# A change to a kernel

A Trainium2 kernel in Tile. Each change is traced through the code before it is run; then its result is given, and at the end why.

## The inputs

From the reference program:

~~~python
D_MODEL = 2048
BATCH = 1
SEQ = 512
DEPTH = 2
HEAD_DIM = 128
RET_HEADS = 6
RET_W = RET_HEADS * HEAD_DIM
RET_CHUNK = 128
DIFF_HEADS = 4
DIFF_QK = HEAD_DIM // 2
DIFF_W = DIFF_HEADS * HEAD_DIM
Q_BLOCK = 128
LRU_W = 768
LRU_BLOCKS = 8
LRU_BW = LRU_W // LRU_BLOCKS
CONV_W = 4
LRU_C = 8.0
D_MIX = RET_W + DIFF_W + LRU_W
SPLIT_SIZES = (RET_W, RET_W, RET_W, RET_W,
               DIFF_W, DIFF_W, DIFF_W, DIFF_W,
               LRU_W, LRU_W)
D_IN = sum(SPLIT_SIZES)
ROPE_THETA = 10000.0
EPS = 1e-6
kernel_name = "hybrid_retention_diffattn_rglru_block"
_drawn_inputs = setup_inputs
def setup_inputs(seed: int = 0) -> dict:
    key = jax.random.key(seed)
    ks = jax.random.split(key, 20)
    f32 = jnp.float32
    x = jax.random.normal(ks[0], (BATCH, SEQ, D_MODEL), f32)
    positions = jnp.broadcast_to(jnp.arange(SEQ, dtype=jnp.int32), (BATCH, SEQ))
    pre_norm_g = 1.0 + 0.05 * jax.random.normal(ks[1], (DEPTH, D_MODEL), f32)
    w_in = jax.random.normal(ks[2], (DEPTH, D_MODEL, D_IN), f32) * (D_MODEL ** -0.5)
    diff_lambda_q1 = 0.1 * jax.random.normal(ks[3], (DEPTH, DIFF_QK), f32)
    diff_lambda_k1 = 0.1 * jax.random.normal(ks[4], (DEPTH, DIFF_QK), f32)
    diff_lambda_q2 = 0.1 * jax.random.normal(ks[5], (DEPTH, DIFF_QK), f32)
    diff_lambda_k2 = 0.1 * jax.random.normal(ks[6], (DEPTH, DIFF_QK), f32)
    diff_subln_g = 1.0 + 0.05 * jax.random.normal(ks[7], (DEPTH, HEAD_DIM), f32)
    lru_conv_w = jax.random.normal(ks[8], (DEPTH, CONV_W, LRU_W), f32) * (CONV_W ** -0.5)
    lru_conv_b = 0.01 * jax.random.normal(ks[9], (DEPTH, LRU_W), f32)
    lru_wa = jax.random.normal(ks[10], (DEPTH, LRU_BLOCKS, LRU_BW, LRU_BW), f32) * (LRU_BW ** -0.5)
    lru_ba = 0.01 * jax.random.normal(ks[11], (DEPTH, LRU_W), f32)
    lru_wx = jax.random.normal(ks[12], (DEPTH, LRU_BLOCKS, LRU_BW, LRU_BW), f32) * (LRU_BW ** -0.5)
    lru_bx = 0.01 * jax.random.normal(ks[13], (DEPTH, LRU_W), f32)
    u = jax.random.uniform(ks[14], (DEPTH, LRU_W), f32, minval=0.9, maxval=0.999)
    s = u ** (1.0 / LRU_C)
    lru_lambda = jnp.log(s) - jnp.log1p(-s)
    w_out = jax.random.normal(ks[15], (DEPTH, D_MIX, D_MODEL), f32) * (D_MIX ** -0.5)
    post_norm_g = 1.0 + 0.05 * jax.random.normal(ks[16], (DEPTH, D_MODEL), f32)
    return {"x": x, "positions": positions, "pre_norm_g": pre_norm_g, "w_in": w_in,
            "diff_lambda_q1": diff_lambda_q1, "diff_lambda_k1": diff_lambda_k1,
            "diff_lambda_q2": diff_lambda_q2, "diff_lambda_k2": diff_lambda_k2,
            "diff_subln_g": diff_subln_g, "lru_conv_w": lru_conv_w, "lru_conv_b": lru_conv_b,
            "lru_wa": lru_wa, "lru_ba": lru_ba, "lru_wx": lru_wx, "lru_bx": lru_bx,
            "lru_lambda": lru_lambda, "w_out": w_out, "post_norm_g": post_norm_g}
def setup_inputs(seed=0):
    import zlib
    import numpy as np
    out = dict(_drawn_inputs(seed))
    spreads = {}
    factors = {'lru_ba': 49.682, 'lru_bx': 29.224}
    for name, (base, spread) in spreads.items():
        noise = np.random.default_rng([zlib.crc32(name.encode()), seed]).standard_normal(out[name].shape)
        drawn = base * np.exp(spread * noise) if base else spread * noise
        out[name] = __import__('jax').numpy.asarray(drawn.astype(out[name].dtype))
    for name, factor in factors.items():
        out[name] = (out[name] * factor).astype(out[name].dtype)
    return out
~~~

## The kernel

This version passes the check below. Parts that the changes do not touch are left out, as marked.

~~~python
import math
from collections import deque
from contextlib import ExitStack
from fractions import Fraction
import numpy as np
import concourse.bass as bass
import concourse.tile as tile
from concourse import mybir
from concourse._compat import with_exitstack
F32 = mybir.dt.float32
F32R = mybir.dt.float32r
I32 = mybir.dt.int32
AF = mybir.ActivationFunctionType
ALU = mybir.AluOpType
AX = mybir.AxisListType
PSUM = bass.MemoryType.PSUM
DRAM = bass.MemoryType.DRAM
P = 128
DM = 2048
S = 512
DEPTH = 2
NK = DM // P
NT = S // P
D_IN = 6656
RET_H = 6
DIFF_H = 4
LRU_W = 768
LRU_T = LRU_W // P
BW = 96
EPS = 1e-6
NU = 77
WBUFS = 3
C_RQ, C_RV, C_RG, C_DQ, C_DK, C_DV, C_DG, C_LX = 0, 1536, 2304, 3072, 3584, 4096, 4608, 5120
PP_G, PP_CW, PP_CB, PP_BA, PP_BX, PP_LAM, PP_SUB, PP_N = 0, 16, 40, 46, 52, 58, 64, 65
CP_INV, CP_SGN, CP_KW, CP_KD, CP_G1, CP_G2, CP_N = 0, 1, 2, 8, 14, 20, 26
CM_ID, CM_RET, CM_DIFF, CM_N = 0, 128, 256, 768
GATE_PAIRS = [(0, 0), (1, 0), (0, 1), (1, 1), (2, 1), (1, 2), (2, 2)]
_INV_RET = [
# ... lines 39 to 47 left out
_INV_DIFF = [
# ... lines 49 to 52 left out
]
def _pieces(scale, bits, count):
    rest = Fraction(62831853071795864769252867665590057683943387987502, 10 ** 49) * scale
    unit = Fraction(2) ** int(rest).bit_length()
    out = []
    for _ in range(count):
        unit /= 2 ** bits
        q = rest // unit * unit
        rest -= q
        out.append(float(q))
    return out
class Pass:
    def __init__(self, form, wsrc, c0, kts, banks, act, evac, defer=False):
        self.form, self.wsrc, self.c0, self.kts = form, wsrc, c0, kts
        self.banks, self.act, self.evac, self.defer = banks, act, evac, defer
@with_exitstack
def tile_hybrid_trunk(ctx, tc, x, pos, ppar, lamqk, w_in, gw, w_out, postg, cp, cm, out):
    nc = tc.nc
    V, A, G, T = nc.vector, nc.scalar, nc.gpsimd, nc.tensor
    const = ctx.enter_context(tc.tile_pool(name="const", bufs=1))
    up = ctx.enter_context(tc.tile_pool(name="up", bufs=NU))
    wp = ctx.enter_context(tc.tile_pool(name="wp", bufs=WBUFS))
    tp = ctx.enter_context(tc.tile_pool(name="tp", bufs=8))
    pb = ctx.enter_context(tc.tile_pool(name="pb", bufs=4, space=PSUM))
    pm = ctx.enter_context(tc.tile_pool(name="pm", bufs=3, space=PSUM))
    pa = ctx.enter_context(tc.tile_pool(name="pa", bufs=1, space=PSUM))
    dp = ctx.enter_context(tc.tile_pool(name="dp", bufs=1, space=DRAM))
    uid = [0]
    def nm(s):
        uid[0] += 1
        return f"{s}_{uid[0]}"
    def U(s, dt=F32):
        return up.tile([P, S], dt, tag="u", name=nm(s))
    def tiny(s, n):
        t = tp.tile([P, 32], F32, tag="tiny", name=nm(s))
        return t[:, :n]
    def SM(s):
        return pm.tile([P, S], F32, tag="sm", name=nm(s))
    x2 = x.rearrange("b s d -> (b s) d")
    out2 = out.rearrange("b s d -> (b s) d")
    xs = dp.tile([S, DM], F32, name="xs")
    cmt = const.tile([P, CM_N], F32, name="cmt")
    cpt = const.tile([P, CP_N], F32, name="cpt")
    nc.sync.dma_start(cmt[:, :256], cm[:, :256])
    ident = cmt[:, CM_ID:CM_ID + P]
    mret = cmt[:, CM_RET:CM_RET + P]
    pp = []
    for l in range(DEPTH):
        pp.append(const.tile([P, PP_N], F32, name=f"pp{l}"))
    nc.sync.dma_start(pp[0], ppar[0])
    mhalf = const.tile([P, 8], F32, name="mhalf")
# ... lines 104 to 108 left out
    def load_chunk(i):
        p, c = chunk_list[i]
        k0 = p.kts[2 * c]
        raw = wp.tile([P, 2, S], F32, tag="raw", name=nm("raw"))
        nc.sync.dma_start(raw, p.wsrc[k0 * P:(k0 + 2) * P, p.c0:p.c0 + S].rearrange("(k p) c -> p k c", p=P))
        hi = wp.tile([P, 2, S], F32R, tag="whi", name=nm("whi"))
        A.copy(hi, raw)
        lo = wp.tile([P, 2, S], F32R, tag="wlo", name=nm("wlo"))
        V.tensor_tensor(lo, raw, hi, op=ALU.subtract)
        chunk_tiles[i] = (hi, lo)
    def ensure(i):
        while loaded[0] <= min(i, len(chunk_list) - 1):
            load_chunk(loaded[0])
            loaded[0] += 1
    side = deque()
    def pump(n=1):
        for _ in range(n):
            for g in list(side)[:2]:
                try:
                    next(g)
                except StopIteration:
                    side.remove(g)
    def drain():
        while side:
            pump()
    cbase = [0]
    def run_pass(p):
        nb = len(p.banks)
        ps = {b: pb.tile([P, S], F32, tag="big", name=nm("big")) for b in p.banks}
        nch = len(p.kts) // 2
        base = cbase[0]
        cbase[0] += nch
        cnt = {b: 0 for b in p.banks}
        total = len(p.kts) * 3
        def mm(c, b):
            hi, lo = chunk_tiles[base + c]
            for kk in range(2):
                ah, al = p.act[p.kts[2 * c + kk]]
                for wt, at in ((hi, ah), (hi, al), (lo, ah)):
                    if p.form == "A":
                        lhsT, rhs = wt[:, kk, b * P:(b + 1) * P], at
                    else:
                        lhsT, rhs = at[:, b * P:(b + 1) * P], wt[:, kk, :]
                    T.matmul(ps[b], lhsT=lhsT, rhs=rhs, start=(cnt[b] == 0), stop=(cnt[b] == total - 1))
                    cnt[b] += 1
            if cnt[b] == total:
                p.evac(b, ps[b])
        order = []
        rest = 0
        if p.defer:
            for c in range(2):
                order += [(c, b) for b in p.banks[:-1]]
            for c in range(2):
                order.append((c, p.banks[-1]))
            rest = 2
        for c in range(rest, nch - 2):
            order += [(c, b) for b in p.banks]
        for b in p.banks:
            order += [(nch - 2, b), (nch - 1, b)]
        for n, (c, b) in enumerate(order):
            ensure(base + max(c, n // nb) + 2)
            mm(c, b)
            if n % 2 == 1:
                pump()
        for c in range(nch):
            del chunk_tiles[base + c]
    cos_r = const.tile([P, S], F32, name="cos_r")
    sin_r = const.tile([P, S], F32, name="sin_r")
    cos_d = const.tile([P, S], F32, name="cos_d")
    sin_d = const.tile([P, S], F32, name="sin_d")
    magic = 12582912.0
    def tables():
        pi_ = U("posi", I32)
        nc.sync.dma_start(pi_, pos.rearrange("b s -> (b s)").partition_broadcast(P))
        nc.sync.dma_start(cpt, cp)
        nc.sync.dma_start(cmt[:, 256:], cm[:, 256:])
        nc.sync.dma_start(pp[1], ppar[1])
        r = U("ang")
        V.tensor_copy(r, pi_)
        V.tensor_scalar(r, r, cpt[:, CP_INV:CP_INV + 1], None, op0=ALU.mult)
        yield
        tau = 2.0 * math.pi
        def turns(src, unit):
            k = U("turn")
            V.tensor_scalar(k, src, 1.0 / unit, magic, op0=ALU.mult, op1=ALU.add)
            V.tensor_scalar(k, k, -magic, None, op0=ALU.add)
            return k
        def take(k, piece):
            V.scalar_tensor_tensor(r, k, -piece, r, op0=ALU.mult, op1=ALU.add)
        pA = _pieces(32768, 10, 6)
        pB = _pieces(1, 8, 6)
        pC = _pieces(1, 16, 3)
        k1 = turns(r, tau * 32768)
        take(k1, pA[0])
        take(k1, pA[1])
        yield
        k2 = turns(r, tau)
        take(k2, pB[0])
        take(k2, pB[1])
        take(k1, pA[2])
        yield
        k3 = turns(r, tau)
        take(k3, pC[0])
        take(k2, pB[2])
        take(k1, pA[3])
        yield
        k4 = turns(r, tau)
        take(k4, pC[0])
        take(k4, pC[1])
        take(k3, pC[1])
        yield
        for k, q in ((k2, pB[3]), (k1, pA[4]), (k2, pB[4]), (k1, pA[5]), (k2, pB[5]), (k3, pC[2]), (k4, pC[2])):
            take(k, q)
        lim = 3.1415925
        V.tensor_scalar(r, r, lim, -lim, op0=ALU.min, op1=ALU.max)
        yield
        rc = U("rc")
        V.scalar_tensor_tensor(rc, r, -1.0, r, op0=ALU.mult, op1=ALU.max)
        V.tensor_scalar(rc, rc, -1.0, math.pi / 2, op0=ALU.mult, op1=ALU.add)
        yield
        A.activation(sin_r[0:64, :], r[0:64, :], AF.Sin)
        A.activation(sin_r[64:128, :], r[0:64, :], AF.Sin, scale=-1.0)
        A.activation(cos_r[0:64, :], rc[0:64, :], AF.Sin)
        A.activation(cos_r[64:128, :], rc[0:64, :], AF.Sin)
        yield
        sg = cpt[64:128, CP_SGN:CP_SGN + 1]
        A.activation(sin_d[0:64, :], r[64:128, :], AF.Sin, scale=sg)
        A.activation(sin_d[64:128, :], r[64:128, :], AF.Sin, scale=sg)
        A.activation(cos_d[0:64, :], rc[64:128, :], AF.Sin)
        A.activation(cos_d[64:128, :], rc[64:128, :], AF.Sin)
        yield
    ssx = const.tile([P, NT, 4], F32, name="ssx")
    ssy = const.tile([P, NT, 4], F32, name="ssy")
    rstd = const.tile([P, NT], F32, name="rstd")
    junk = const.tile([P, S], F32, name="junk")
    lamneg = const.tile([P, DEPTH], F32, name="lamneg")
    lruc = const.tile([P, DEPTH, LRU_T], F32, name="lruc")
    subg = const.tile([P, DEPTH], F32, name="subg")
    def rsqrt_mean(dst, src, n, w):
        t = tiny("ms", w)
        V.tensor_scalar(t, src, 1.0 / n, EPS, op0=ALU.mult, op1=ALU.add)
        G.tensor_tensor(dst, t, mhalf[:, :w], op=ALU.pow)
    def layer_params(l):
        lam_init = 0.8 - 0.6 * math.exp(-0.3 * l)
        lq = U("lq")
        nc.sync.dma_start(lq[:, :256], lamqk[l].partition_broadcast(P))
        d = tiny("dots", 2)
        for j in range(2):
            V.tensor_tensor(lq[:, 256 + 64 * j:320 + 64 * j], lq[:, 128 * j:128 * j + 64],
                            lq[:, 128 * j + 64:128 * j + 128], op=ALU.mult)
            V.tensor_reduce(d[:, j:j + 1], lq[:, 256 + 64 * j:320 + 64 * j], op=ALU.add, axis=AX.X)
        yield
        two = tiny("two", 8)
        V.memset(two, 2.0)
        log2e = 1.4426950408889634
        V.tensor_scalar(d, d, log2e, None, op0=ALU.mult)
        e = tiny("e", 2)
        G.tensor_tensor(e, two[:, :2], d, op=ALU.pow)
        yield
        V.tensor_tensor(lamneg[:, l:l + 1], e[:, 1:2], e[:, 0:1], op=ALU.subtract)
        V.tensor_scalar(lamneg[:, l:l + 1], lamneg[:, l:l + 1], -lam_init, None, op0=ALU.add)
        V.tensor_scalar(subg[:, l:l + 1], pp[l][:, PP_SUB:PP_SUB + 1], 1.0 - lam_init, None, op0=ALU.mult)
        lam = pp[l][:, PP_LAM:PP_LAM + LRU_T]
        na = tiny("na", LRU_T)
        V.tensor_scalar(na, lam, -1.0, None, op0=ALU.mult)
        V.tensor_tensor(na, na, lam, op=ALU.min)
        V.tensor_scalar(na, na, log2e, None, op0=ALU.mult)
        u = tiny("u", LRU_T)
        G.tensor_tensor(u, two[:, :LRU_T], na, op=ALU.pow)
        yield
        den = tiny("den", LRU_T)
        V.tensor_scalar(den, u, 2.0, None, op0=ALU.add)
        V.reciprocal(den, den)
        V.tensor_tensor(u, u, den, op=ALU.mult)
        s2 = tiny("s2", LRU_T)
        V.tensor_tensor(s2, u, u, op=ALU.mult)
        acc = tiny("acc", LRU_T)
        V.tensor_scalar(acc, s2, 1.0 / 19, 1.0 / 17, op0=ALU.mult, op1=ALU.add)
        for n in (15, 13, 11, 9, 7, 5, 3, 1):
            V.tensor_tensor(acc, acc, s2, op=ALU.mult)
            V.tensor_scalar(acc, acc, 1.0 / n, None, op0=ALU.add)
        V.tensor_tensor(acc, acc, u, op=ALU.mult)
        mn = tiny("mn", LRU_T)
        V.tensor_scalar(mn, lam, 0.0, None, op0=ALU.min)
        V.scalar_tensor_tensor(acc, acc, -2.0, mn, op0=ALU.mult, op1=ALU.add)
        V.tensor_scalar(lruc[:, l, :], acc, 8.0, None, op0=ALU.mult)
        yield
    def layer_rstd(st):
        ss = tiny("ss", NT)
        V.tensor_reduce(ss, ssx, op=ALU.add, axis=AX.X)
        rsqrt_mean(rstd, ss, DM, NT)
        yield
        ps = SM("rsb")
        for tb in range(NT):
            rb = tp.tile([P, P], F32, tag="rb", name=nm("rb"), bufs=2)
            V.tensor_copy(rb, rstd[:, tb:tb + 1].to_broadcast([P, P]))
            T.transpose(ps[:, tb * P:(tb + 1) * P], rb, ident)
        st["rsb"] = U("rsb")
        V.tensor_copy(st["rsb"], ps)
        yield
    def rope(st, raw, dst, key, kind):
        t2 = U("rt2")
        if kind == "ret":
# ... lines 312 to 318 left out
        G.tensor_tensor(raw, raw, t2, op=ALU.add)
        dst[key] = raw
        yield
    def evac_rope(st, ps, dst, key, kind):
        raw = U("qk")
        V.tensor_tensor(raw, ps, st["rsb"], op=ALU.mult)
        side.append(rope(st, raw, dst, key, kind))
    def diff_attention(l, st):
# ... lines 327 to 329 left out
        s0s, s1s, wts, accs, pws = {}, {}, {}, {}, {}
# ... lines 331 to 367 left out
        def stage_c(i, h):
            if h == 0:
                accs[i] = pa.tile([P, S], F32, tag="acc", name=nm("acc"))
# ... lines 371 to 402 left out
        def f(tb, ps):
            t = U("dv")
            A.activation(t, ps, AF.Identity, scale=rstd[:, tb:tb + 1])
            st["dv"][tb] = t
# ... lines 407 to 412 left out
        def f(tb, ps):
            s = silu_gate(ps, tb, S, "dgs")
            V.scalar_tensor_tensor(s, ps, rstd[:, tb:tb + 1], s, op0=ALU.mult, op1=ALU.mult)
            st["dg"][tb] = s
        return f
    def diff_final(l, st):
        for tb in range(NT):
            V.tensor_tensor(st["dod"][tb], st["dod"][tb], st["dg"][tb], op=ALU.mult)
        yield
        for h in range(DIFF_H):
            ps = SM("dT")
            for tb in range(NT):
                T.transpose(ps[:, tb * P:(tb + 1) * P], st["dod"][tb][:, h * P:(h + 1) * P], ident)
            hi, lo = U("mhi", F32R), U("mlo", F32R)
            A.activation(hi, ps, AF.Identity, scale=subg[:, l:l + 1])
            V.scalar_tensor_tensor(lo, ps, subg[:, l:l + 1], hi, op0=ALU.mult, op1=ALU.subtract)
            st["mix"][6 + h] = (hi, lo)
            yield
    def lru_half(l, st, hf):
        pr = pp[l]
        wts = []
        for g in range(2):
            w = {}
            for q, (a, b) in enumerate(((0, 4), (4, 7))):
                raw = U("gwr")
                nw = (b - a) * P
                nc.sync.dma_start(raw[:, :nw], gw[l, hf, g, :, a * P:b * P])
                hi, lo = U("gwh", F32R), U("gwl", F32R)
                A.copy(hi[:, :nw], raw[:, :nw])
                V.tensor_tensor(lo[:, :nw], raw[:, :nw], hi[:, :nw], op=ALU.subtract)
                for i in range(a, b):
                    w[GATE_PAIRS[i]] = (hi[:, (i - a) * P:(i - a + 1) * P], lo[:, (i - a) * P:(i - a + 1) * P])
            wts.append(w)
        yield
        xc, xh, xl = [], [], []
        for j in range(3):
            t = 3 * hf + j
            lx = st["lx"][t]
            cw = [pr[:, PP_CW + 4 * t + q:PP_CW + 4 * t + q + 1] for q in range(4)]
            c = U("xc")
            V.tensor_scalar(c, lx, cw[3], pr[:, PP_CB + t:PP_CB + t + 1], op0=ALU.mult, op1=ALU.add)
            for q in (2, 1, 0):
                d = 3 - q
                V.scalar_tensor_tensor(c[:, d:], lx[:, :S - d], cw[q], c[:, d:], op0=ALU.mult, op1=ALU.add)
            h = U("xh", F32R)
            A.copy(h, c)
            lo = U("xl", F32R)
            V.tensor_tensor(lo, c, h, op=ALU.subtract)
            xc.append(c), xh.append(h), xl.append(lo)
            yield
        gates = [[], []]
        for g in range(2):
            for m in range(3):
                ks = [k for k in range(3) if (k, m) in wts[g]]
                ps = SM("gate")
                n = 0
                for k in ks:
                    wh, wl = wts[g][k, m]
                    for wt, at in ((wh, xh[k]), (wh, xl[k]), (wl, xh[k])):
                        T.matmul(ps, lhsT=wt, rhs=at, start=(n == 0), stop=(n == 3 * len(ks) - 1))
                        n += 1
                t = 3 * hf + m
                o = U("gt")
                bcol = (PP_BA, PP_BX)[g] + t
                A.activation(o, ps, AF.Sigmoid, bias=pr[:, bcol:bcol + 1])
                gates[g].append(o)
                if g == 1:
                    G.tensor_tensor(o, o, xc[m], op=ALU.mult)
                yield
        nms, as_ = [], []
        for j in range(3):
            t = 3 * hf + j
            c = lruc[:, l, t:t + 1]
            a = U("la")
            A.activation(a, gates[0][j], AF.Exp, scale=c)
            th = U("lt")
            A.activation(th, gates[0][j], AF.Tanh, scale=c)
            a2 = gates[0][j]
            G.tensor_tensor(a2, a, a, op=ALU.mult)
            V.scalar_tensor_tensor(a2, a2, 1.0, th, op0=ALU.add, op1=ALU.mult)
            nms.append(a2), as_.append(a)
            yield
# ... lines 495 to 502 left out
    def evac_lx(st, ps, t):
        o = U("lx")
        V.tensor_tensor(o, ps, st["rsb"], op=ALU.mult)
        st["lx"][t] = o
# ... lines 507 to 511 left out
        G.tensor_tensor(s, s, o, op=ALU.mult)
# ... lines 513 to 524 left out
        ps = SM("rs")
# ... lines 526 to 558 left out
        ss = tiny("rss", 4)
# ... lines 560 to 570 left out
    def ret_all(l, st, heads):
        for h in heads:
            yield from ret_head(l, st, h)
# ... lines 574 to 585 left out
    def evac_rvg(st, items):
        def f(tb, ps):
            gl = [j for j, (kind, h) in enumerate(items) if kind == "g"]
            if gl:
                g0, g1 = gl[0] * P, (gl[-1] + 1) * P
                s = silu_gate(ps[:, g0:g1], tb, g1 - g0, "rgs")
            for j, (kind, h) in enumerate(items):
                d = st["rv" if kind == "v" else "rg"]
                if h not in d:
                    d[h] = U("r" + kind)
                dst = d[h][:, tb * P:(tb + 1) * P]
                src = ps[:, j * P:(j + 1) * P]
                if kind == "v":
                    if j % 2:
                        A.activation(dst, src, AF.Identity, scale=rstd[:, tb:tb + 1])
                    else:
                        V.tensor_scalar(dst, src, rstd[:, tb:tb + 1], None, op0=ALU.mult)
                else:
                    V.scalar_tensor_tensor(dst, src, rstd[:, tb:tb + 1], s[:, j * P - g0:(j + 1) * P - g0],
                                           op0=ALU.mult, op1=ALU.mult)
        return f
    def load_x(l, tb, st):
        src = x2 if l == 0 else xs
        for n in range(4):
            t = U("xr")
            nc.sync.dma_start(t, src[tb * P:(tb + 1) * P, n * S:(n + 1) * S])
            st["xr"][tb, n] = t
    def evac_y(l, st, n):
        def f(tb, ps):
            y = U("y")
            V.tensor_tensor(y, ps, st["pg"][n], op=ALU.mult)
            A.activation(junk, ps, AF.Square, accum_out=ssy[:, tb, n:n + 1])
            st["y"][tb, n] = y
            if n == 3:
                finish(l, st, tb)
        return f
    def finish(l, st, tb):
        ss = tiny("sy", 1)
        V.tensor_reduce(ss, ssy[:, tb, :], op=ALU.add, axis=AX.X)
        rs = tiny("ry", 1)
        rsqrt_mean(rs, ss, DM, 1)
        last = l == DEPTH - 1
        for n in range(4):
            y = st["y"].pop((tb, n))
            V.scalar_tensor_tensor(y, y, rs, st["xr"].pop((tb, n)), op0=ALU.mult, op1=ALU.add)
            dst = out2 if last else xs
            nc.sync.dma_start(dst[tb * P:(tb + 1) * P, n * S:(n + 1) * S], y)
            if not last:
                if "h" not in st["next"]:
                    st["next"]["h"] = {}
                hn = st["next"]["h"]
                ps = SM("hT")
                for j in range(4):
                    T.transpose(ps[:, j * P:(j + 1) * P], y[:, j * P:(j + 1) * P], ident)
                A.activation(junk, y, AF.Square, accum_out=ssx[:, tb, n:n + 1])
                for j in range(4):
                    k = 4 * n + j
                    if k not in hn:
                        hn[k] = (U("hhi", F32R), U("hlo", F32R))
                    hi, lo = (t[:, tb * P:(tb + 1) * P] for t in hn[k])
                    g = pp[l + 1][:, PP_G + k:PP_G + k + 1]
                    A.activation(hi, ps[:, j * P:(j + 1) * P], AF.Identity, scale=g)
                    V.scalar_tensor_tensor(lo, ps[:, j * P:(j + 1) * P], g, hi, op0=ALU.mult, op1=ALU.subtract)
    def new_state():
        return {k: {} for k in ("h", "dq", "dk", "dv", "dg", "lx", "lg", "lh", "rq", "rk", "rv", "rg", "ro",
                                "mix", "y", "xr", "pg")}
    states = [new_state() for _ in range(DEPTH)]
    for l in range(DEPTH - 1):
        states[l]["next"] = states[l + 1]
    allk = list(range(NK))
    outk = list(range(10, 16)) + list(range(0, 6)) + list(range(6, 10))
    layer_passes = []
    for l in range(DEPTH):
        st = states[l]
        W = w_in[l]
        tbs = list(range(NT))
        def A_(c0, evac):
            return Pass("A", W, c0, allk, tbs, st["h"], evac)
        def B_(c0, evac, defer=False):
            return Pass("B", W, c0, allk, tbs, st["h"], evac, defer)
        def ev_rq(st, base):
            def f(b, ps):
                i = base + b
                evac_rope(st, ps, st["rq"] if i < 6 else st["rk"], i % 6, "ret")
            return f
        def ev_l(st, base):
            def f(b, ps):
                i = base + b
                if i < 6:
                    evac_lx(st, ps, i)
                else:
                    evac_lg(st, ps, i - 6)
            return f
        seq = [
            (B_(C_DV, evac_dv(st), l > 0), []),
            (A_(C_DQ, lambda b, ps, st=st: evac_rope(st, ps, st["dq"], b, "diff")), []),
            (A_(C_DK, lambda b, ps, st=st: evac_rope(st, ps, st["dk"], b, "diff")),
             [lambda st=st, l=l: diff_attention(l, st)]),
            (A_(C_LX, ev_l(st, 0)), [lambda st=st, l=l: lru_half(l, st, 0)]),
# ... lines 685 to 697 left out
        WO = w_out[l]
        for n in range(4):
            groups = [tbs] if n < 3 else [[0, 1], [2, 3]]
            for g in groups:
                seq.append((Pass("B", WO, n * S, outk, g, st["mix"], evac_y(l, st, n)), []))
        layer_passes.append(seq)
        for p, _ in seq:
            passes.append(p)
            for c in range(len(p.kts) // 2):
                chunk_list.append((p, c))
    st = states[0]
    nat = {}
    def start_block(n):
        for tb in range(NT):
            t = U("x0")
            nc.sync.dma_start(t, x2[tb * P:(tb + 1) * P, n * S:(n + 1) * S])
            nat[tb, n] = t
    def start_h(k):
        n, j = divmod(k, 4)
        ps = SM("hT")
        for tb in range(NT):
            T.transpose(ps[:, tb * P:(tb + 1) * P], nat[tb, n][:, j * P:(j + 1) * P], ident)
        hi, lo = U("hhi", F32R), U("hlo", F32R)
        g = pp[0][:, PP_G + k:PP_G + k + 1]
        A.activation(hi, ps, AF.Identity, scale=g)
        V.scalar_tensor_tensor(lo, ps, g, hi, op0=ALU.mult, op1=ALU.subtract)
        st["h"][k] = (hi, lo)
    def start():
        for n in range(4):
            if n:
                for k in range(4 * n, 4 * n + 4):
                    start_h(k)
                    if k % 2:
                        yield
            for tb in range(NT):
                A.activation(junk, nat[tb, n], AF.Square, accum_out=ssx[:, tb, n:n + 1])
    start_block(0)
    ensure(0)
    start_block(1)
    ensure(1)
    start_block(2)
    start_block(3)
    for k in range(4):
        start_h(k)
    for n in range(1, 4):
        for k in range(4 * n, 4 * n + 4):
            start_h(k)
    for n in range(4):
        for tb in range(NT):
            A.activation(junk, nat[tb, n], AF.Square, accum_out=ssx[:, tb, n:n + 1])
    nat.clear()
    for l in range(DEPTH):
        st = states[l]
        if l == 0:
            side.append(layer_rstd(st))
            side.append(tables())
            side.append(layer_params(0))
            side.append(layer_params(1))
        else:
            side.append(layer_rstd(st))
        for i, (p, tasks) in enumerate(layer_passes[l]):
            if i == 13:
                drain()
                for n in range(4):
                    st["pg"][n] = U("pg")
                    nc.sync.dma_start(st["pg"][n], postg[l, n * S:(n + 1) * S].partition_broadcast(P))
            if i == 15:
# ... lines 765 to 770 left out
            for t in tasks:
                side.append(t())
_CONST = {}
def _constants():
    f32 = np.float32
    idx = np.arange(P, dtype=np.float64)
    lg = np.log1p(-np.power(2.0, -5.0 - np.arange(RET_H)))
    cp = np.zeros((P, CP_N), f32)
    cp[:64, CP_INV] = np.array(_INV_RET, np.uint32).view(f32)
    cp[64:96, CP_INV] = np.array(_INV_DIFF, np.uint32).view(f32)
    cp[96:128, CP_INV] = np.array(_INV_DIFF, np.uint32).view(f32)
    cp[:, CP_SGN] = np.where(np.arange(P) >= 96, -1.0, 1.0)
    sc = P ** -0.5
    cp[:, CP_KW:CP_KW + 6] = np.exp(-(idx[:, None] + 1.0) * lg[None, :]) * sc
    cp[:, CP_KD:CP_KD + 6] = np.exp((P - 1.0 - idx[:, None]) * lg[None, :]) * sc
    cp[:, CP_G1:CP_G1 + 6] = np.exp((idx[:, None] + 1.0) * lg[None, :])
    cp[:, CP_G2:CP_G2 + 6] = np.exp(2.0 * (idx[:, None] + 1.0) * lg[None, :]) / P
    cm = np.zeros((P, CM_N), f32)
    cm[:, CM_ID:CM_ID + P] = np.eye(P)
    i = np.arange(P)
    cm[:, CM_RET:CM_RET + P] = (i[None, :] >= i[:, None])
    cm[:, CM_DIFF + 384:CM_DIFF + 512] = np.where(i[None, :] <= i[:, None], 0.0, -1e30)
    return cp, cm
def _param_block(inp):
    f32 = np.float32
    pp = np.zeros((DEPTH, P, PP_N), f32)
    pp[:, :, PP_G:PP_G + NK] = np.asarray(inp["pre_norm_g"]).reshape(DEPTH, NK, P).transpose(0, 2, 1)
    cw = np.asarray(inp["lru_conv_w"]).reshape(DEPTH, 4, LRU_T, P)
    pp[:, :, PP_CW:PP_CW + 24] = cw.transpose(0, 3, 2, 1).reshape(DEPTH, P, 24)
    for col, name in ((PP_CB, "lru_conv_b"), (PP_BA, "lru_ba"), (PP_BX, "lru_bx"), (PP_LAM, "lru_lambda")):
        pp[:, :, col:col + LRU_T] = np.asarray(inp[name]).reshape(DEPTH, LRU_T, P).transpose(0, 2, 1)
    pp[:, :, PP_SUB] = np.asarray(inp["diff_subln_g"])
    return pp
def _gate_blocks(inp):
    out = np.zeros((DEPTH, 2, 2, P, len(GATE_PAIRS) * P), np.float32)
    for g, name in enumerate(("lru_wa", "lru_wx")):
        w = np.asarray(inp[name])
        for l in range(DEPTH):
            for hf in range(2):
                full = np.zeros((384, 384), np.float32)
                for b in range(4):
                    full[b * BW:(b + 1) * BW, b * BW:(b + 1) * BW] = w[l, 4 * hf + b]
                for i, (k, m) in enumerate(GATE_PAIRS):
                    out[l, hf, g, :, i * P:(i + 1) * P] = full[k * P:(k + 1) * P, m * P:(m + 1) * P]
    return out
def kernel(**inputs):
    import concourse.bacc as _bacc
    from concourse.bass_utils import run_bass_kernel_spmd as _run
    cp, cm = _constants()
    lam = np.concatenate([np.asarray(inputs[f"diff_lambda_{n}"]) for n in ("q1", "k1", "q2", "k2")], axis=1)
    arrays = {
        "in_x": np.asarray(inputs["x"]),
        "in_pos": np.asarray(inputs["positions"]),
        "in_ppar": _param_block(inputs),
        "in_lamqk": lam,
        "in_w_in": np.asarray(inputs["w_in"]),
        "in_gw": _gate_blocks(inputs),
        "in_w_out": np.asarray(inputs["w_out"]),
        "in_postg": np.asarray(inputs["post_norm_g"]),
        "in_cp": cp,
        "in_cm": cm,
    }
    arrays = {k: np.ascontiguousarray(v) for k, v in arrays.items()}
    nc = _bacc.Bacc("TRN2", target_bir_lowering=False, num_devices=1)
    args = [nc.dram_tensor(k, v.shape, mybir.dt.from_np(v.dtype), kind="ExternalInput").ap()
            for k, v in arrays.items()]
    args.append(nc.dram_tensor("out_0", (1, S, DM), F32, kind="ExternalOutput").ap())
    with tile.TileContext(nc) as tc:
        tile_hybrid_trunk(tc, *args)
    r = _run(nc, [arrays], core_ids=[0])
    return r.results[0]["out_0"]
~~~

## The check

Each version is built for the chip and then run in the instruction-level simulator with its race detector on. The run must end, and the outputs must be finite and agree with the reference within bounds. A version can fail by a data race, a semaphore race, a deadlock, NaN or inf, wrong values, a read of memory that it has not written, or a refusal by the build. The simulator fills memory that was never written with NaN and refuses most reads of bytes that still belong to an earlier tile. Tile gives a tile its slot at its first write; tiles of one tag take their slots in the order in which the code first writes them, while other ready work may be reordered; a deadlock over slots is found when the kernel is built.

## Change 1, to the kernel above

~~~diff
--- before.py
+++ after.py
@@ -10,6 +10,7 @@
 F32 = mybir.dt.float32
 F32R = mybir.dt.float32r
 I32 = mybir.dt.int32
+BF16 = mybir.dt.bfloat16
 AF = mybir.ActivationFunctionType
 ALU = mybir.AluOpType
 AX = mybir.AxisListType
@@ -22,6 +23,7 @@
 NK = DM // P
 NT = S // P
 D_IN = 6656
+D_MIX = 2048
 RET_H = 6
 DIFF_H = 4
 LRU_W = 768
@@ -30,11 +32,11 @@
 EPS = 1e-6
 NU = 77
 WBUFS = 3
+NWARM = 12
 C_RQ, C_RV, C_RG, C_DQ, C_DK, C_DV, C_DG, C_LX = 0, 1536, 2304, 3072, 3584, 4096, 4608, 5120
-PP_G, PP_CW, PP_CB, PP_BA, PP_BX, PP_LAM, PP_SUB, PP_N = 0, 16, 40, 46, 52, 58, 64, 65
+PP_G, PP_CW, PP_CB, PP_BA, PP_BX, PP_LAM, PP_SUB, PP_SB, PP_N = 0, 16, 40, 46, 52, 58, 64, 65, 69
 CP_INV, CP_SGN, CP_KW, CP_KD, CP_G1, CP_G2, CP_N = 0, 1, 2, 8, 14, 20, 26
 CM_ID, CM_RET, CM_DIFF, CM_N = 0, 128, 256, 768
-GATE_PAIRS = [(0, 0), (1, 0), (0, 1), (1, 1), (2, 1), (1, 2), (2, 2)]
 _INV_RET = [
     1065353216, 1063071321, 1061099790, 1059396409, 1057924709, 1056341746, 1054144565, 1052246229,
     1050606087, 1049189025, 1047353397, 1045237791, 1043409929, 1041830679, 1040466226, 1038387316,
@@ -62,11 +64,11 @@
         out.append(float(q))
     return out
 class Pass:
-    def __init__(self, form, wsrc, c0, kts, banks, act, evac, defer=False):
-        self.form, self.wsrc, self.c0, self.kts = form, wsrc, c0, kts
+    def __init__(self, form, wsrc, kts, banks, act, evac, defer=False):
+        self.form, self.wsrc, self.kts = form, wsrc, kts
         self.banks, self.act, self.evac, self.defer = banks, act, evac, defer
 @with_exitstack
-def tile_hybrid_trunk(ctx, tc, x, pos, ppar, lamqk, w_in, gw, w_out, postg, cp, cm, out):
+def tile_hybrid_trunk(ctx, tc, x, xt, pos, ppar, lamqk, w_in, gw, w_out, postg, cp, cm, out):
     nc = tc.nc
     V, A, G, T = nc.vector, nc.scalar, nc.gpsimd, nc.tensor
     const = ctx.enter_context(tc.tile_pool(name="const", bufs=1))
@@ -93,13 +95,13 @@
     xs = dp.tile([S, DM], F32, name="xs")
     cmt = const.tile([P, CM_N], F32, name="cmt")
     cpt = const.tile([P, CP_N], F32, name="cpt")
-    nc.sync.dma_start(cmt[:, :256], cm[:, :256])
     ident = cmt[:, CM_ID:CM_ID + P]
     mret = cmt[:, CM_RET:CM_RET + P]
     pp = []
     for l in range(DEPTH):
         pp.append(const.tile([P, PP_N], F32, name=f"pp{l}"))
-    nc.sync.dma_start(pp[0], ppar[0])
+    nc.scalar.dma_start(pp[0], ppar[0])
+    nc.gpsimd.dma_start(cmt[:, :256], cm[:, :256])
     mhalf = const.tile([P, 8], F32, name="mhalf")
     G.memset(mhalf, -0.5)
     passes = []
@@ -108,13 +110,14 @@
     loaded = [0]
     def load_chunk(i):
         p, c = chunk_list[i]
-        k0 = p.kts[2 * c]
         raw = wp.tile([P, 2, S], F32, tag="raw", name=nm("raw"))
-        nc.sync.dma_start(raw, p.wsrc[k0 * P:(k0 + 2) * P, p.c0:p.c0 + S].rearrange("(k p) c -> p k c", p=P))
         hi = wp.tile([P, 2, S], F32R, tag="whi", name=nm("whi"))
-        A.copy(hi, raw)
         lo = wp.tile([P, 2, S], F32R, tag="wlo", name=nm("wlo"))
-        V.tensor_tensor(lo, raw, hi, op=ALU.subtract)
+        src = p.wsrc[c].rearrange("p (k c) -> p k c", k=2)
+        for a, b in (((0, 1), (1, 2)) if i == 0 else ((0, 2),)):
+            nc.sync.dma_start(raw[:, a:b, :], src[:, a:b, :])
+            A.copy(hi[:, a:b, :], raw[:, a:b, :])
+            V.tensor_tensor(lo[:, a:b, :], raw[:, a:b, :], hi[:, a:b, :], op=ALU.subtract)
         chunk_tiles[i] = (hi, lo)
     def ensure(i):
         while loaded[0] <= min(i, len(chunk_list) - 1):
@@ -156,10 +159,8 @@
         order = []
         rest = 0
         if p.defer:
-            for c in range(2):
-                order += [(c, b) for b in p.banks[:-1]]
-            for c in range(2):
-                order.append((c, p.banks[-1]))
+            order += [(c, b) for c in range(2) for b in p.banks[:2]]
+            order += [(c, b) for b in p.banks[2:] for c in range(2)]
             rest = 2
         for c in range(rest, nch - 2):
             order += [(c, b) for b in p.banks]
@@ -179,10 +180,10 @@
     magic = 12582912.0
     def tables():
         pi_ = U("posi", I32)
-        nc.sync.dma_start(pi_, pos.rearrange("b s -> (b s)").partition_broadcast(P))
-        nc.sync.dma_start(cpt, cp)
-        nc.sync.dma_start(cmt[:, 256:], cm[:, 256:])
-        nc.sync.dma_start(pp[1], ppar[1])
+        nc.gpsimd.dma_start(pi_, pos.rearrange("b s -> (b s)").partition_broadcast(P))
+        nc.gpsimd.dma_start(cpt, cp)
+        nc.gpsimd.dma_start(cmt[:, 256:], cm[:, 256:])
+        nc.gpsimd.dma_start(pp[1], ppar[1])
         r = U("ang")
         V.tensor_copy(r, pi_)
         V.tensor_scalar(r, r, cpt[:, CP_INV:CP_INV + 1], None, op0=ALU.mult)
@@ -251,7 +252,7 @@
     def layer_params(l):
         lam_init = 0.8 - 0.6 * math.exp(-0.3 * l)
         lq = U("lq")
-        nc.sync.dma_start(lq[:, :256], lamqk[l].partition_broadcast(P))
+        nc.gpsimd.dma_start(lq[:, :256], lamqk[l].partition_broadcast(P))
         d = tiny("dots", 2)
         for j in range(2):
             V.tensor_tensor(lq[:, 256 + 64 * j:320 + 64 * j], lq[:, 128 * j:128 * j + 64],
@@ -432,19 +433,15 @@
         pr = pp[l]
         wts = []
         for g in range(2):
-            w = {}
-            for q, (a, b) in enumerate(((0, 4), (4, 7))):
-                raw = U("gwr")
-                nw = (b - a) * P
-                nc.sync.dma_start(raw[:, :nw], gw[l, hf, g, :, a * P:b * P])
-                hi, lo = U("gwh", F32R), U("gwl", F32R)
-                A.copy(hi[:, :nw], raw[:, :nw])
-                V.tensor_tensor(lo[:, :nw], raw[:, :nw], hi[:, :nw], op=ALU.subtract)
-                for i in range(a, b):
-                    w[GATE_PAIRS[i]] = (hi[:, (i - a) * P:(i - a + 1) * P], lo[:, (i - a) * P:(i - a + 1) * P])
-            wts.append(w)
+            raw, hi, lo = U("gwr"), U("gwh", F32R), U("gwl", F32R)
+            nw = 4 * BW
+            nc.gpsimd.dma_start(raw[:BW, :nw], gw[l, hf, g])
+            A.copy(hi[:BW, :nw], raw[:BW, :nw])
+            V.tensor_tensor(lo[:BW, :nw], raw[:BW, :nw], hi[:BW, :nw], op=ALU.subtract)
+            wts.append((hi, lo))
         yield
         xc, xh, xl = [], [], []
+        x4h, x4l = U("x4h", F32R), U("x4l", F32R)
         for j in range(3):
             t = 3 * hf + j
             lx = st["lx"][t]
@@ -456,29 +453,32 @@
                 V.scalar_tensor_tensor(c[:, d:], lx[:, :S - d], cw[q], c[:, d:], op0=ALU.mult, op1=ALU.add)
             h = U("xh", F32R)
             A.copy(h, c)
+            A.copy(x4h[32 * j:32 * j + 32, :], c[BW:P, :])
             lo = U("xl", F32R)
-            V.tensor_tensor(lo, c, h, op=ALU.subtract)
+            V.tensor_tensor(lo[:BW, :], c[:BW, :], h[:BW, :], op=ALU.subtract)
+            V.tensor_tensor(x4l[32 * j:32 * j + 32, :], c[BW:P, :], h[BW:P, :], op=ALU.subtract)
             xc.append(c), xh.append(h), xl.append(lo)
             yield
-        gates = [[], []]
+        xh.append(x4h), xl.append(x4l)
+        gates = [[U("gt") for _ in range(3)] for _ in range(2)]
         for g in range(2):
-            for m in range(3):
-                ks = [k for k in range(3) if (k, m) in wts[g]]
+            wh, wl = wts[g]
+            for b in range(4):
                 ps = SM("gate")
-                n = 0
-                for k in ks:
-                    wh, wl = wts[g][k, m]
-                    for wt, at in ((wh, xh[k]), (wh, xl[k]), (wl, xh[k])):
-                        T.matmul(ps, lhsT=wt, rhs=at, start=(n == 0), stop=(n == 3 * len(ks) - 1))
-                        n += 1
-                t = 3 * hf + m
-                o = U("gt")
-                bcol = (PP_BA, PP_BX)[g] + t
-                A.activation(o, ps, AF.Sigmoid, bias=pr[:, bcol:bcol + 1])
-                gates[g].append(o)
-                if g == 1:
-                    G.tensor_tensor(o, o, xc[m], op=ALU.mult)
+                cols = slice(b * BW, (b + 1) * BW)
+                for n, (wt, at) in enumerate(((wh, xh[b]), (wh, xl[b]), (wl, xh[b]))):
+                    T.matmul(ps[:BW, :], lhsT=wt[:BW, cols], rhs=at[:BW, :], start=(n == 0), stop=(n == 2))
+                if b < 3:
+                    bcol = (PP_BA, PP_BX)[g] + 3 * hf + b
+                    A.activation(gates[g][b][:BW, :], ps[:BW, :], AF.Sigmoid, bias=pr[:BW, bcol:bcol + 1])
+                else:
+                    bcol = PP_SB + 2 * g + hf
+                    for j in range(3):
+                        A.activation(gates[g][j][BW:P, :], ps[32 * j:32 * j + 32, :], AF.Sigmoid,
+                                     bias=pr[32 * j:32 * j + 32, bcol:bcol + 1])
                 yield
+        for j in range(3):
+            G.tensor_tensor(gates[1][j], gates[1][j], xc[j], op=ALU.mult)
         nms, as_ = [], []
         for j in range(3):
             t = 3 * hf + j
@@ -608,61 +608,68 @@
         src = x2 if l == 0 else xs
         for n in range(4):
             t = U("xr")
-            nc.sync.dma_start(t, src[tb * P:(tb + 1) * P, n * S:(n + 1) * S])
+            nc.gpsimd.dma_start(t, src[tb * P:(tb + 1) * P, n * S:(n + 1) * S])
             st["xr"][tb, n] = t
     def evac_y(l, st, n):
         def f(tb, ps):
             y = U("y")
+            A.activation(junk, ps, AF.Square, accum_out=ssy[:, tb, n:n + 1])
             V.tensor_tensor(y, ps, st["pg"][n], op=ALU.mult)
-            A.activation(junk, ps, AF.Square, accum_out=ssy[:, tb, n:n + 1])
             st["y"][tb, n] = y
             if n == 3:
-                finish(l, st, tb)
+                ss = tiny("sy", 1)
+                V.tensor_reduce(ss, ssy[:, tb, :], op=ALU.add, axis=AX.X)
+                st["ry"][tb] = tiny("ry", 1)
+                rsqrt_mean(st["ry"][tb], ss, DM, 1)
+                if tb % 2:
+                    for q in range(4):
+                        for t in (tb - 1, tb):
+                            finish(l, st, t, q)
+                    if l < DEPTH - 1:
+                        for q in range(4):
+                            for t in (tb - 1, tb):
+                                A.activation(junk, st["y"][t, q], AF.Square, accum_out=ssx[:, t, q:q + 1])
         return f
-    def finish(l, st, tb):
-        ss = tiny("sy", 1)
-        V.tensor_reduce(ss, ssy[:, tb, :], op=ALU.add, axis=AX.X)
-        rs = tiny("ry", 1)
-        rsqrt_mean(rs, ss, DM, 1)
+    def finish(l, st, tb, n):
         last = l == DEPTH - 1
-        for n in range(4):
-            y = st["y"].pop((tb, n))
-            V.scalar_tensor_tensor(y, y, rs, st["xr"].pop((tb, n)), op0=ALU.mult, op1=ALU.add)
-            dst = out2 if last else xs
-            nc.sync.dma_start(dst[tb * P:(tb + 1) * P, n * S:(n + 1) * S], y)
-            if not last:
-                if "h" not in st["next"]:
-                    st["next"]["h"] = {}
-                hn = st["next"]["h"]
-                ps = SM("hT")
-                for j in range(4):
-                    T.transpose(ps[:, j * P:(j + 1) * P], y[:, j * P:(j + 1) * P], ident)
-                A.activation(junk, y, AF.Square, accum_out=ssx[:, tb, n:n + 1])
-                for j in range(4):
-                    k = 4 * n + j
-                    if k not in hn:
-                        hn[k] = (U("hhi", F32R), U("hlo", F32R))
-                    hi, lo = (t[:, tb * P:(tb + 1) * P] for t in hn[k])
-                    g = pp[l + 1][:, PP_G + k:PP_G + k + 1]
-                    A.activation(hi, ps[:, j * P:(j + 1) * P], AF.Identity, scale=g)
-                    V.scalar_tensor_tensor(lo, ps[:, j * P:(j + 1) * P], g, hi, op0=ALU.mult, op1=ALU.subtract)
+        rs, y, xr = st["ry"][tb], st["y"][tb, n], st["xr"].pop((tb, n))
+        if last and n == 3:
+            A.activation(y, y, AF.Identity, scale=rs)
+            G.tensor_tensor(y, y, xr, op=ALU.add)
+        else:
+            V.scalar_tensor_tensor(y, y, rs, xr, op0=ALU.mult, op1=ALU.add)
+        dst = out2 if last else xs
+        nc.gpsimd.dma_start(dst[tb * P:(tb + 1) * P, n * S:(n + 1) * S], y)
+        if not last:
+            hn = st["next"]["h"]
+            ps = SM("hT")
+            for j in range(4):
+                T.transpose(ps[:, j * P:(j + 1) * P], y[:, j * P:(j + 1) * P], ident)
+            for j in range(4):
+                k = 4 * n + j
+                if k not in hn:
+                    hn[k] = (U("hhi", F32R), U("hlo", F32R))
+                hi, lo = (t[:, tb * P:(tb + 1) * P] for t in hn[k])
+                g = pp[l + 1][:, PP_G + k:PP_G + k + 1]
+                A.activation(hi, ps[:, j * P:(j + 1) * P], AF.Identity, scale=g)
+                V.scalar_tensor_tensor(lo, ps[:, j * P:(j + 1) * P], g, hi, op0=ALU.mult, op1=ALU.subtract)
     def new_state():
         return {k: {} for k in ("h", "dq", "dk", "dv", "dg", "lx", "lg", "lh", "rq", "rk", "rv", "rg", "ro",
-                                "mix", "y", "xr", "pg")}
+                                "mix", "y", "ry", "xr", "pg")}
     states = [new_state() for _ in range(DEPTH)]
     for l in range(DEPTH - 1):
         states[l]["next"] = states[l + 1]
     allk = list(range(NK))
-    outk = list(range(10, 16)) + list(range(0, 6)) + list(range(6, 10))
+    outk = list(range(10, 16)) + list(range(0, 10))
     layer_passes = []
     for l in range(DEPTH):
         st = states[l]
         W = w_in[l]
         tbs = list(range(NT))
         def A_(c0, evac):
-            return Pass("A", W, c0, allk, tbs, st["h"], evac)
+            return Pass("A", W[c0 // S], allk, tbs, st["h"], evac)
         def B_(c0, evac, defer=False):
-            return Pass("B", W, c0, allk, tbs, st["h"], evac, defer)
+            return Pass("B", W[c0 // S], allk, tbs, st["h"], evac, defer)
         def ev_rq(st, base):
             def f(b, ps):
                 i = base + b
@@ -699,57 +706,44 @@
         for n in range(4):
             groups = [tbs] if n < 3 else [[0, 1], [2, 3]]
             for g in groups:
-                seq.append((Pass("B", WO, n * S, outk, g, st["mix"], evac_y(l, st, n)), []))
+                seq.append((Pass("B", WO[n], outk, g, st["mix"], evac_y(l, st, n)), []))
         layer_passes.append(seq)
         for p, _ in seq:
             passes.append(p)
             for c in range(len(p.kts) // 2):
                 chunk_list.append((p, c))
     st = states[0]
-    nat = {}
-    def start_block(n):
-        for tb in range(NT):
-            t = U("x0")
-            nc.sync.dma_start(t, x2[tb * P:(tb + 1) * P, n * S:(n + 1) * S])
-            nat[tb, n] = t
     def start_h(k):
-        n, j = divmod(k, 4)
-        ps = SM("hT")
-        for tb in range(NT):
-            T.transpose(ps[:, tb * P:(tb + 1) * P], nat[tb, n][:, j * P:(j + 1) * P], ident)
+        t = U("xT")
+        nc.scalar.dma_start(t, xt[k * P:(k + 1) * P, :])
         hi, lo = U("hhi", F32R), U("hlo", F32R)
         g = pp[0][:, PP_G + k:PP_G + k + 1]
-        A.activation(hi, ps, AF.Identity, scale=g)
-        V.scalar_tensor_tensor(lo, ps, g, hi, op0=ALU.mult, op1=ALU.subtract)
+        A.activation(hi, t, AF.Identity, scale=g)
+        V.scalar_tensor_tensor(lo, t, g, hi, op0=ALU.mult, op1=ALU.subtract)
         st["h"][k] = (hi, lo)
-    def start():
+    def start_norm():
         for n in range(4):
-            if n:
-                for k in range(4 * n, 4 * n + 4):
-                    start_h(k)
-                    if k % 2:
-                        yield
             for tb in range(NT):
-                A.activation(junk, nat[tb, n], AF.Square, accum_out=ssx[:, tb, n:n + 1])
-    start_block(0)
-    ensure(0)
-    start_block(1)
-    ensure(1)
-    start_block(2)
-    start_block(3)
-    for k in range(4):
+                t = U("x0")
+                nc.gpsimd.dma_start(t, x2[tb * P:(tb + 1) * P, n * S:(n + 1) * S])
+                A.activation(junk, t, AF.Square, accum_out=ssx[:, tb, n:n + 1])
+            yield
+            yield
+        yield from layer_rstd(st)
+    warm = const.tile([P, S], BF16, name="warm")
+    G.memset(warm, 0.0)
+    wps = SM("warm")
+    for n in range(NWARM):
+        T.matmul(wps, lhsT=warm[:, :P], rhs=warm, start=(n == 0), stop=(n == NWARM - 1))
+    V.tensor_copy(junk[:, :1], wps[:, :1])
+    for k in range(NK):
+        if k % 2 == 0:
+            ensure(k // 2)
         start_h(k)
-    for n in range(1, 4):
-        for k in range(4 * n, 4 * n + 4):
-            start_h(k)
-    for n in range(4):
-        for tb in range(NT):
-            A.activation(junk, nat[tb, n], AF.Square, accum_out=ssx[:, tb, n:n + 1])
-    nat.clear()
     for l in range(DEPTH):
         st = states[l]
         if l == 0:
-            side.append(layer_rstd(st))
+            side.append(start_norm())
             side.append(tables())
             side.append(layer_params(0))
             side.append(layer_params(1))
@@ -760,7 +754,7 @@
                 drain()
                 for n in range(4):
                     st["pg"][n] = U("pg")
-                    nc.sync.dma_start(st["pg"][n], postg[l, n * S:(n + 1) * S].partition_broadcast(P))
+                    nc.gpsimd.dma_start(st["pg"][n], postg[l, n * S:(n + 1) * S].partition_broadcast(P))
             if i == 15:
                 load_x(l, 0, st)
                 load_x(l, 1, st)
@@ -770,7 +764,6 @@
             run_pass(p)
             for t in tasks:
                 side.append(t())
-_CONST = {}
 def _constants():
     f32 = np.float32
     idx = np.arange(P, dtype=np.float64)
@@ -791,41 +784,54 @@
     cm[:, CM_RET:CM_RET + P] = (i[None, :] >= i[:, None])
     cm[:, CM_DIFF + 384:CM_DIFF + 512] = np.where(i[None, :] <= i[:, None], 0.0, -1e30)
     return cp, cm
-def _param_block(inp):
+def _lru_order():
+    order = []
+    for hf in range(2):
+        for j in range(3):
+            order += range((4 * hf + j) * BW, (4 * hf + j + 1) * BW)
+            order += range((4 * hf + 3) * BW + 32 * j, (4 * hf + 3) * BW + 32 * j + 32)
+    return np.array(order)
+def _param_block(inp, lru):
     f32 = np.float32
     pp = np.zeros((DEPTH, P, PP_N), f32)
     pp[:, :, PP_G:PP_G + NK] = np.asarray(inp["pre_norm_g"]).reshape(DEPTH, NK, P).transpose(0, 2, 1)
-    cw = np.asarray(inp["lru_conv_w"]).reshape(DEPTH, 4, LRU_T, P)
+    cw = np.asarray(inp["lru_conv_w"])[:, :, lru].reshape(DEPTH, 4, LRU_T, P)
     pp[:, :, PP_CW:PP_CW + 24] = cw.transpose(0, 3, 2, 1).reshape(DEPTH, P, 24)
     for col, name in ((PP_CB, "lru_conv_b"), (PP_BA, "lru_ba"), (PP_BX, "lru_bx"), (PP_LAM, "lru_lambda")):
-        pp[:, :, col:col + LRU_T] = np.asarray(inp[name]).reshape(DEPTH, LRU_T, P).transpose(0, 2, 1)
+        v = np.asarray(inp[name])[:, lru]
+        pp[:, :, col:col + LRU_T] = v.reshape(DEPTH, LRU_T, P).transpose(0, 2, 1)
     pp[:, :, PP_SUB] = np.asarray(inp["diff_subln_g"])
+    for g, name in enumerate(("lru_ba", "lru_bx")):
+        for hf in range(2):
+            pp[:, :BW, PP_SB + 2 * g + hf] = np.asarray(inp[name])[:, (4 * hf + 3) * BW:(4 * hf + 4) * BW]
     return pp
 def _gate_blocks(inp):
-    out = np.zeros((DEPTH, 2, 2, P, len(GATE_PAIRS) * P), np.float32)
-    for g, name in enumerate(("lru_wa", "lru_wx")):
-        w = np.asarray(inp[name])
-        for l in range(DEPTH):
-            for hf in range(2):
-                full = np.zeros((384, 384), np.float32)
-                for b in range(4):
-                    full[b * BW:(b + 1) * BW, b * BW:(b + 1) * BW] = w[l, 4 * hf + b]
-                for i, (k, m) in enumerate(GATE_PAIRS):
-                    out[l, hf, g, :, i * P:(i + 1) * P] = full[k * P:(k + 1) * P, m * P:(m + 1) * P]
-    return out
+    w = np.stack([np.asarray(inp["lru_wa"]), np.asarray(inp["lru_wx"])], axis=1)
+    w = w.reshape(DEPTH, 2, 2, 4, BW, BW)
+    return w.transpose(0, 2, 1, 4, 3, 5).reshape(DEPTH, 2, 2, BW, 4 * BW)
+def _chunks(w):
+    d, r, c = w.shape
+    w = w.reshape(d, r // (2 * P), 2, P, c // S, S)
+    return w.transpose(0, 4, 1, 3, 2, 5).reshape(d, c // S, r // (2 * P), P, 2 * S)
 def kernel(**inputs):
     import concourse.bacc as _bacc
     from concourse.bass_utils import run_bass_kernel_spmd as _run
     cp, cm = _constants()
+    lru = _lru_order()
+    x = np.asarray(inputs["x"])
+    w_in, w_out = np.asarray(inputs["w_in"]), np.asarray(inputs["w_out"])
+    cols = np.concatenate([np.arange(C_LX), C_LX + lru, C_LX + LRU_W + lru])
+    rows = np.concatenate([D_MIX - LRU_W + lru, np.arange(D_MIX - LRU_W)])
     lam = np.concatenate([np.asarray(inputs[f"diff_lambda_{n}"]) for n in ("q1", "k1", "q2", "k2")], axis=1)
     arrays = {
-        "in_x": np.asarray(inputs["x"]),
+        "in_x": x,
+        "in_xt": x[0].T,
         "in_pos": np.asarray(inputs["positions"]),
-        "in_ppar": _param_block(inputs),
+        "in_ppar": _param_block(inputs, lru),
         "in_lamqk": lam,
-        "in_w_in": np.asarray(inputs["w_in"]),
+        "in_w_in": _chunks(w_in[:, :, cols]),
         "in_gw": _gate_blocks(inputs),
-        "in_w_out": np.asarray(inputs["w_out"]),
+        "in_w_out": _chunks(w_out[:, rows, :]),
         "in_postg": np.asarray(inputs["post_norm_g"]),
         "in_cp": cp,
         "in_cm": cm,
~~~

### Trace

1. The hunks, in the diff's order.
- Constants: `BF16`, `D_MIX`, `NWARM`, and `PP_SB` at columns 65 to 68, with `PP_N` 69. `GATE_PAIRS` goes.
- `Pass` loses `c0`, and the kernel gains `xt`.
- The `cm` and `pp` loads change queue.
- `load_chunk` reads pre-chunked weights, and chunk 0 goes in two halves (tags `raw`, `whi`, `wlo`).
- The defer order becomes bank pairs.
- `tables` and `layer_params` DMAs move to gpsimd.
- `lru_half` has four 96-wide gate blocks, with `x4h`/`x4l` and preallocated `gates`.
- `evac_y`/`finish` work by pairs, with `ry` in tag `tiny`.
- `outk` is respelled. The start loads `xT`, and `start_norm` and the warm-up matmuls are new.
- The host code permutes LRU channels and chunks the weights.

2. Arguments. The dict order is x, xt, pos, ppar, lamqk, w_in, gw, w_out, postg, cp, cm, then the output; the signature matches. `in_xt` is [2048, 512], so `xt[k*P:(k+1)*P, :]` is [128, 512], which fits `U("xT")`.

3. Do the chunks hold the right weights? For w_in, `_chunks` reshapes to (2, 8, 2, 128, 13, 512) and transposes to (d, column block, chunk, partition, k, column). The result is (2, 13, 8, 128, 1024). `W[c0 // S][c]` holds rows 256c to 256c+255, with k outside the 512 columns, as `"p (k c) -> p k c"` reads it. Starts 3072, 3584, 4096, 4608 and 5120 give blocks 6 to 10. Chunk 0 takes halves 0:1 and 1:2; chunk 7 covers rows 1792 to 2047. The callers of the retention passes are left out; 1536 is block 3, and three blocks cover the 1536 RV/RG columns. For w_out, rows are permuted to 1280+lru first, then 0 to 1279. `outk` is 10..15, 0..9, the same list as before, so chunk 0 pairs mix 10 and 11 with LRU rows. The weights agree.

4. Is the LRU permutation consistent? For hf=0, j=0, `_lru_order` gives channels 0 to 95, then 288 to 319; for hf=1, j=2, it gives 576 to 671, then 736 to 767. The lx and lg columns, conv weights, three per-channel vectors, lambda and w_out rows all use `lru`. Block 3 of a half lies on partitions 96:128 of three tiles, and `x4h[32*j:32*j+32]` gathers it in order. `PP_SB + 2*g + hf` holds block 3's bias on rows 0 to 95, and the scatter takes `ps[32j:32j+32]` with that bias to `gates[g][j][BW:P]`. Order survives both ways.

5. Gate matmuls. `_gate_blocks` yields [96, 384], row i and column b*96+o, so `lhsT=wt[:BW, cols]` computes the sum over i of w[i,o]x[i]. Operands have K=96, M=96, N=512, and the output is one PSUM bank. `start` is true at n=0 and `stop` at n=2. Unwritten bytes? `xl[j]`, `x4h`, `x4l`, `hi` and `lo` are written on 0:96 only, and each printed reader takes `[:BW]`. A gate tile gets 0:96 from its own block and 96:128 at b=3, all before the G multiplies it over 128 partitions. `A.copy` and the subtractions write F32R tiles. The two inputs of `x4l` both start at partition 96, so the Trainium skill's warning about Vector inputs in different quadrants does not bite. Moves from 96 to 0, 32 or 64 cover 32 partitions each. `lru_final` and the end of `lru_half` are left out.

6. Is rstd traced before its first reader? Pass 0 has 32 entries and pumps at odd n. Bank 0 evacuates at n=25, before that pump, after pumps at n=1 to 23: twelve. `start_norm` spends eight on its four blocks, writes rstd on the ninth and rsb on the tenth. Second in line, `tables` makes nine yields and finishes on the tenth. `evac_dv` therefore reads a written rstd, and DQ finds `st["rsb"]`. `layer_params` starts at pumps 11 and 12 and has four segments ending in yields, so it is through the writes by pump 16, before `diff_attention` is appended.

7. Start slots. `ensure(k // 2)` emits eight chunks with WBUFS=3. Does chunk 3 lock? Its whi write needs chunk 0's readers, which need only chunk 0 and h[0], h[1], none of them behind chunk 3. Those h tiles use tag `u`: 16 xT plus 32 h is 48 of 77. In the defer order, n=2 asks for chunk 3 while chunk 0 is last read at n=6; matmul n=6 does not use chunk 3, so ready work proceeds.

8. `finish` by pairs. In pass 16 at tb=1, live `u` tiles are 32 mix, 1 pg, 14 y and at least 8 xr: 55. Eight xr go and 32 h arrive, reaching 79 of 77 if no y is freed, since the Squares trail. Is this a cycle? The Squares need only finished y tiles, and mix tiles are freed by pass 17's matmuls, which need weight chunks and two of four `big` banks, not a new `u` slot. The transposes ahead of them take at most two `sm` slots for the blocked q=3, and three exist. Slots are released without the blocked h write. Where xr 2 and 3 are loaded is left out; an earlier load adds 8, so q=2 may block as well: four `hT` tiles against three slots. The Squares of q=0 and q=1, ready then, still free four y tiles, and further y and xr tiles follow as their arithmetic finishes. A worse squeeze, but no wait leads back to itself.

9. `tiny` has 8 slots: pass 16 writes sy, ms, ry twice, six. At the last layer `st["next"]` is not touched, and `y` at n=3 goes through ACT, then G, both SBUF. xs stores and reloads are tracked through the DRAM tile.

10. Warm-up. bf16 zeros go through 12 matmuls into one bank; column 0 is copied into junk, which ACT overwrites later. The values are finite zeros. Inside `evac_y`, swapping the Square and the multiply leaves two readers of one bank, which Tile orders.

11. Space, per partition, in bytes: up 157,696; wp 36,864; tiny 1,024; rb 1,024; sum 196,608. Const, small tiles rounded to 32: cmt 3,072, cpt 128, pp 576, mhalf 32, four tables 8,192, ssx and ssy 128, rstd 32, junk 2,048, lamneg 32, lruc 64, subg 32, warm 1,024: 15,360. Total 211,968 against about 212,800. The printed tiles fit by about 800; tiles in left-out lines cannot be added.

12. Weighing: no printed line yields a fault. The riskiest new access is the whole-tile G read of `gates[1][j]`, closed by the b=3 writes to `gates[g][j][BW:P]`. Remaining doubt is the tight space and the slot pressure of step 8. The forecast is that it passes.

Verdict before the run: it passes the check (chance of passing: 80 in 100).

### Result

The version passed the check.

## Why change 1 passed

A near version read memory that it had not written, or went out of bounds:

~~~text
RuntimeError: Attempt to read data for sbuf tensor rstd_93 (id: 17) accessed memory that's uninitialized
~~~

From that version to this one:

~~~diff
--- before.py
+++ after.py
@@ -728,5 +728,6 @@
                 nc.gpsimd.dma_start(t, x2[tb * P:(tb + 1) * P, n * S:(n + 1) * S])
                 A.activation(junk, t, AF.Square, accum_out=ssx[:, tb, n:n + 1])
-                yield
+            yield
+            yield
         yield from layer_rstd(st)
     warm = const.tile([P, S], BF16, name="warm")
~~~

`evac_dv` reads `rstd[:, tb:tb + 1]`, and the only writer is `layer_rstd`, now reached at the tail of `start_norm`. Both are emitted as Python runs, so the generator must get there before the first evacuation. That order comes from the code.

Pass 0 has 32 entries with four banks. Entries 0 to 23 cover chunks 0 to 5; bank 0 finishes at n=25 and evacuates inside `mm`, before that entry's `pump()`. Pumps at n=1, 3, ..., 23 come first: twelve. Here each of the four blocks ends in two yields, so eight pumps use them up and the ninth writes `rstd`, three pumps early.

In the near version the yield stood inside `for tb in range(NT)`: sixteen yields, so `rstd` would be written on the seventeenth pump. Pass 0 makes only sixteen, and its evacuations follow 12, 13, 14 and 15 pumps. All four read an unwritten tile, which is what the message says of `rstd_93`. Replacing that yield by two yields after the loop is the whole difference.

In the kernel before the change, the Squares were emitted ahead of the passes and `layer_rstd(st)` stood first in `side`, so the first pump wrote `rstd`.

The trace in hindsight. Step 6 decided it: twelve pumps before bank 0 evacuates, `rstd` on the ninth. Its counts hold, including nine yields in `tables` and the start of the two `layer_params` at pumps 11 and 12. Step 12 names the `gates[1][j]` read as the riskiest access, whereas the near version broke at the `rstd` read that step 6 had already closed. Step 8 had to allow for the left-out place of the later xr loads, and step 11 counted the printed tiles alone (211,968 of about 212,800 bytes). The pass settles both for the build and the simulator: the space fits and no slot cycle forms. A run on the chip is not run.

To carry over. When a tile's write moves into a generator that a pump steps, count the yields ahead of the write against the pumps made before the first reader is emitted.
